# A change to a kernel

A Trainium2 kernel in raw Bass. Each change is traced through the code before it is run; then its result is given, and at the end why.

## The inputs

From the reference program:

~~~python
D_MODEL = 2048
BATCH = 1
SEQ = 256
DEPTH = 2
HEAD_DIM = 64
EPS = 1e-6
NEG = -1e30
A_WIDTH = D_MODEL // 2
A_BLOCKS = 16
A_BLOCK = A_WIDTH // A_BLOCKS
CONV_WIDTH = 4
RG_C = 8.0
B_HEADS = (D_MODEL // 2) // HEAD_DIM
B_WIDTH = B_HEADS * HEAD_DIM
DILATION_PAIRS = ((128, 1), (512, 4), (2048, 16))
EVEN_IN = 2 * A_WIDTH + 3 * B_WIDTH
EVEN_MIX = A_WIDTH + B_WIDTH
C_HEADS = D_MODEL // (2 * HEAD_DIM)
C_QK = HEAD_DIM
C_V = 2 * HEAD_DIM
ODD_IN = C_HEADS * (4 * C_QK + C_V)
ODD_MIX = C_HEADS * C_V
Q_BLOCK = 128
ROPE_THETA = 500000.0
ROT_DIM = HEAD_DIM // 4
D_FF = -(-8 * D_MODEL // (3 * 256)) * 256
N_EVEN = (DEPTH + 1) // 2
N_ODD = DEPTH // 2
kernel_name = "hybrid_rglru_dilated_diffattn_encoder"
~~~

The reference program's inputs, by name, type and shape:

~~~text
x: float32 [1, 256, 2048]
norm_mix_pre: float32 [2, 2048]
norm_mix_post: float32 [2, 2048]
norm_ffn_pre: float32 [2, 2048]
norm_ffn_post: float32 [2, 2048]
ev_w_in: float32 [1, 2048, 5120]
ev_conv_w: float32 [1, 4, 1024]
ev_conv_b: float32 [1, 1024]
ev_w_r: float32 [1, 2, 16, 64, 64]
ev_b_r: float32 [1, 2, 1024]
ev_w_i: float32 [1, 2, 16, 64, 64]
ev_b_i: float32 [1, 2, 1024]
ev_lam: float32 [1, 2, 1024]
ev_w_out: float32 [1, 2048, 2048]
od_w_in: float32 [1, 2048, 6144]
od_lam_q1: float32 [1, 64]
od_lam_k1: float32 [1, 64]
od_lam_q2: float32 [1, 64]
od_lam_k2: float32 [1, 64]
od_subln: float32 [1, 128]
od_w_out: float32 [1, 2048, 2048]
ffn_w_gate: float32 [2, 2048, 5632]
ffn_w_up: float32 [2, 2048, 5632]
ffn_w_down: float32 [2, 5632, 2048]
~~~

## The kernel

This version passes the check below. Parts that the changes do not touch are left out, as marked.

~~~python
import math
from contextlib import ExitStack
import numpy as np
import concourse.bass as bass
from concourse import mybir
F32 = mybir.dt.float32
F32R = mybir.dt.float32r
BF16 = mybir.dt.bfloat16
ALU = mybir.AluOpType
ACT = mybir.ActivationFunctionType
AX = mybir.AxisListType
P = 128
T = 256
NT = T // P
D = 2048
KC = 512
KT = KC // P
NC = D // KC
EPS = 1e-6
NEG = -1e30
HD = 64
SCALE = HD ** -0.5
ROT = HD // 4
AW = D // 2
AT = AW // P
CONV = 4
# ... lines 27 to 35 left out
XP = T + CONV - 1
PAR = 3 * 2 * AT + (CONV + 1) * AT
C_LAM, C_BR, C_BI, C_CW, C_CB = 0, 2 * AT, 4 * AT, 6 * AT, 6 * AT + CONV * AT
HEADS_OF_GROUP = 8
SERIES = 9
class Task:
    def __init__(self, kind, b=0, layer=None, slot=None, k=(0, KT), src=None, what=None, g=0, t=0, c=0, i=0,
                 n=0, u=0, s=0, head=0, head_free=0, v_group=0, evac=None):
        self.kind, self.b, self.layer = kind, b, layer
        self.slot, self.k = slot, k
        self.src, self.what = src, what
# ... lines 47 to 49 left out
        self.rope = 0
# ... lines 51 to 53 left out
    def __init__(self, u, kg, n, first, last, w, cb=0, region="h", layer=0):
        self.u, self.n, self.first, self.last, self.layer = u, n, first, last, layer
        self.w, self.kg, self.cb, self.lhs = w, kg, cb, (region, kg)
        self.recurrent = w == "ev_out" and kg < 2
        self.adds, self.starts = w in ("ev_out", "od_out", "down"), w != "down" and kg == 0
        self.pre, self.early, self.mid, self.post = [], [], [], []
# ... lines 60 to 64 left out
    def __init__(self, layer=0, tasks=None, peeled=None, loop=None, tail=None):
        self.layer, self.tasks, self.peeled, self.loop, self.tail = layer, tasks, peeled, loop, tail
def ahead(u, lead):
    return u + 1 + min(lead, 1 + max(u, 0) // 2)
# ... lines 69 to 77 stand in the diff
def mixer_slots(plan, layer):
    slots, evacs, b = [], {}, 2 * layer
    def unit(w, kg, cb, region, first, last):
        slots.append(plan.slot(w, kg, plan.n, first, last, cb=cb, region=region, layer=layer))
        plan.n += last
# ... lines 83 to 89 left out
    def put(slot, front=False, **what):
        task = Task(layer=layer, b=b, **what)
        slots[slot].post.insert(0, task) if front else slots[slot].post.append(task)
        return task
    for what, g, cb in order:
# ... lines 95 to 104 left out
        for cb in range(NC):
# ... lines 106 to 112 left out
        for kind, lag in (("s0", 0), ("pt", 1), ("pv", 2), ("s", 0)):
# ... lines 114 to 145 left out
        put(PAR_SLOT, kind="load_parameters")
# ... lines 147 to 151 left out
        put(KEYS_SLOT, kind="zero_keys")
# ... lines 153 to 155 left out
def half(slot, t, *between):
    if not between:
        return [Task("half", slot=slot, t=t)]
    return [Task("half", slot=slot, t=t, k=(0, 1)), *between, Task("half", slot=slot, t=t, k=(1, KT))]
def hi(u):
    return Task("hi", u=u)
def lo(u):
    return Task("lo", u=u)
def add_output(slot, t):
    return [Task("add_output", slot=slot, t=t)] if slot.adds else []
def run(slots):
    tasks = []
# ... lines 168 to 176 left out
def first_boundary(slots):
    update, turn, square = boundary_tasks(0)
    for c in range(NC - 1):
        slots[c].mid += [turn(c + 1, t) for t in range(NT)]
        chunks = [0, 1] if c == 0 else [c + 1]
        post = [square(c2, t) for c2 in chunks for t in range(NT)]
        if c + 2 < NC:
            post = [update(c + 2, t) for t in range(NT)] + post
# ... lines 185 to 190 left out
def boundary(b, before, after):
    update, turn, square = boundary_tasks(b)
    s0, s1, s2, s3 = before
    u = s0.u
    def y_square(slot, t):
        return Task("y_square", b, slot=slot, t=t)
    def rms_y(t):
        return Task("rms_y", b, t=t)
    def y_gain(c, t):
        return Task("y_gain", b, c=c, t=t)
    tasks = half(s0, 0) + [hi(u + 3), lo(u + 2)] + half(s1, 0) + add_output(s0, 0) + [y_square(s0, 0), y_gain(0, 0)]
# ... lines 202 to 204 left out
    tasks += [hi(u + 5), lo(u + 4)] if after else []
    tasks += add_output(s1, 1) + [y_square(s1, 1)] + half(s3, 0) + half(s2, 1)
    tasks += add_output(s3, 0) + [y_square(s3, 0), rms_y(0), update(0, 0)] + add_output(s2, 1)
    if not after:
        tasks += [y_gain(3, 0), update(1, 0), Task("store", c=0, t=0), y_square(s2, 1), update(2, 0), update(3, 0)]
        tasks += [Task("store", c=2, t=0), y_gain(1, 1), y_gain(2, 1)] + half(s3, 1) + add_output(s3, 1)
        tasks += [y_square(s3, 1), rms_y(1), y_gain(3, 1)]
        for c in (0, 2):
# ... lines 213 to 220 stand in the diff
    tasks += half(f, 1, turn(2, 0)) + [y_gain(3, 1), hi(u + 8), square(1, 1), update(3, 0), lo(u + 7)]
    tasks += half(g, 0, turn(2, 1)) + [hi(u + 9), update(3, 1), lo(u + 8)]
    tasks += half(g, 1, turn(3, 0)) + [square(2, 0), square(2, 1), square(3, 0)]
    tasks += half(h, 0, turn(3, 1)) + [square(3, 1), Task("rms_x", b), hi(u + 10), lo(u + 9)] + half(h, 1) + h.post
    return tasks
def number(plan, tasks):
    for task in tasks:
# ... lines 228 to 242 stand in the diff
            plan.pt[task.n] = task.e
        elif task.kind in ("rms_x", "rms_y"):
            task.stat, task.sq = plan.stats, plan.squares
            plan.stat[task.kind, task.b, task.t] = plan.stats
            plan.stats += 1
        elif task.kind in ("square", "y_square"):
# ... lines 249 to 256 stand in the diff
            task.stat = plan.stat["rms_x", task.b, 0]
        if task.kind == "update":
            if task.b:
                task.stat, task.update = plan.stat["rms_y", task.b, task.t], plan.updates
# ... lines 261 to 268 stand in the diff
        if task.kind == "s":
            task.prev_pt = plan.pt.get(task.n - 1)
        if task.kind == "half" and not task.slot.recurrent:
            region, kg = task.slot.lhs
            key = ("x", task.slot.b) if region == "h" else ("y", task.slot.layer)
            task.e = task.slot.block_e + task.t if task.slot.w == "down" else plan.ready[(*key, kg, task.t)]
def make_plan():
    plan, before = Plan(), None
    for layer in range(2):
# ... lines 278 to 287 left out
        tasks = (start + run(slots[NC:-NC]) + boundary(2 * layer + 1, slots[-NC:], head[:NC]) + run(head[NC:]))
        number(plan, tasks)
        plan.parts.append(Part(layer, tasks=tasks))
# ... lines 291 to 301 left out
        for t in range(NT):
            plan.read["tok", t] = plan.e - NT + t
        before = [plan.slot("down", 0, plan.n - NC + cb, True, True, cb=cb, region="y", layer=layer) for cb in range(NC)]
        for slot in before:
            slot.block_e = plan.e - NT
    tasks = boundary(4, before, [])
    number(plan, tasks)
    plan.parts.append(Part(tasks=tasks))
    return plan
# ... lines 311 to 317 stand in the diff
    x_rows = x[0].rearrange("(t p) d -> p t d", p=P)
    out_rows = out[0].rearrange("(t p) d -> p t d", p=P)
    with ExitStack() as ctx:
        def sb(name, shape, dt=F32):
            return ctx.enter_context(nc.sbuf_tensor(name, shape, dt))
        def sem(name):
            return ctx.enter_context(nc.semaphore(name))
# ... lines 325 to 327 left out
        xs = sb("xs", [P, NT, D])
# ... lines 329 to 333 left out
        tok = sb("tok", [P, NT, KC])
        stage = sb("stage", [P, NT, KC])
        gx = sb("gx", [P, max(AT * XP, D)])
        gq = sb("gq", [P, D])
# ... lines 338 to 344 left out
        ropes = sb("ropes", [P, NT, 4 * (ROT // 2)])
        ident = sb("ident", [P, P])
        sub_gain = sb("sub_gain", [P, CV])
        junk = sb("junk", [P, KC], BF16)
        par = sb("par", [P, PAR])
        rot = sb("rot", [P, 2, KC // HD, ROT])
        lqk = rot[:, :, :, :].rearrange("p a b c -> p (a b c)")
# ... lines 352 to 360 stand in the diff
        rg_x = [gq[:, 1024 + T * i:1024 + T * (i + 1)] for i in range(2)]
        rg_h = gq[:, 1536:2048].rearrange("p (d t) -> p d t", d=2)
        flat = yacc[:, :, :].rearrange("p t d -> p (t d)")
        halves = [flat[:, 2048 + 512 * i:2560 + 512 * i] for i in range(4)]
        for flat_buf in (qT[1][:, :, :].rearrange("p k t -> p (k t)"), kz_flat[:, KT * T:2 * KT * T]):
# ... lines 366 to 378 left out
        tp = [ctx.enter_context(nc.psum_tensor(f"tp{i}", [P, KT, P], F32)) for i in range(2)]
        sc = ctx.enter_context(nc.psum_tensor("sc", [P, 2, T], F32))
        pv = ctx.enter_context(nc.psum_tensor("pv", [P, 2, T], F32))
# ... lines 382 to 390 left out
        tp_done = sem("tp_done")
        tp_free = [sem(f"tp_free{i}") for i in range(2)]
        t_hi = sem("t_hi")
# ... lines 394 to 400 stand in the diff
        var_done = sem("var_done")
        var_part = sem("var_part")
# ... lines 403 to 409 stand in the diff
        s_done = sem("s_done")
        max_part = sem("max_part")
        nmx_done = sem("nmx_done")
# ... lines 413 to 423 left out
        zero_done = sem("zero_done")
# ... lines 425 to 442 left out
        def wait_event(eng, e):
            eng.wait_ge(tp_free[e % 2], e // 2 + 1)
# ... lines 445 to 448 left out
        def operand(lhs, hi, k, t):
            region, kg = lhs
            if region == "y" and kg < 2:
                src = y_hi if hi else y_lo
            else:
                src, kg = (h_hi if hi else h_lo), kg - 2 * (region == "y")
            return src[:, kg * KT + k, t * P:(t + 1) * P]
        def region_of(task):
            t = task.t
            if task.src == "x" or task.g >= 2:
# ... lines 459 to 466 stand in the diff
                for ks, landed_half in ((slice(0, KT // 2), first_landed), (slice(KT // 2, KT), landed[0])):
                    sp.dma_start(raw[0][:, ks, :], src.rearrange("(k p) n -> p k n", p=P)[:, ks, :]).then_inc(landed_half, 16)
            def load(u, src, it=0):
                if u >= RAW:
                    sp.wait_ge(lo_done, u - RAW + 1 + 12 * it)
                sp.dma_start(raw[u % RAW][:, :, :], src.rearrange("(k p) n -> p k n", p=P)).then_inc(landed[u % RAW], 16)
# ... lines 473 to 479 stand in the diff
                                 (C_BI, ev_b_i[0].rearrange("d (i p) -> (d i) p", p=P)),
                                 (C_CW, ev_conv_w[0].rearrange("j (i p) -> (j i) p", p=P)),
                                 (C_CB, ev_conv_b[0].rearrange("(i p) -> i p", p=P))):
                    sp.dma_start(packed[row:row + src.shape[0], :], src).then_inc(par_in, 16)
                for i, src in enumerate((od_lam_q1, od_lam_k1, od_lam_q2, od_lam_k2)):
                    sp.dma_start(lqk[:, HD * i:HD * (i + 1)], src[0].partition_broadcast(P)).then_inc(par_in, 16)
                sp.dma_start(sub_gain[:, :], od_subln[0].partition_broadcast(P)).then_inc(par_in, 16)
                sp.dma_start(logc[:, :, :], log_count.rearrange("(t p) k -> p t k", p=P)).then_inc(par_in, 16)
                sp.dma_start(ropes[:, :, :], rope.rearrange("(t p) k -> p t k", p=P)).then_inc(par_in, 16)
            def recurrence_weights(i):
                for j, w in enumerate((ev_w_r, ev_w_i)):
                    for half in range(2):
                        p0 = HD * half
                        sp.dma_start(rg_w[i % 2][p0:p0 + HD, 2 * j:2 * j + 2, p0:p0 + HD],
                                      w[0, :, 2 * i + half].rearrange("d e f -> e d f")).then_inc(rgw_in[i % 2], 16)
            def gains(b):
                if b == 1:
# ... lines 497 to 510 stand in the diff
                src = weights[slot.w][slot.layer][rows, slot.cb * KC:(slot.cb + 1) * KC]
                if slot.u:
# ... lines 513 to 518 stand in the diff
                if task.kind == "half" and task.t == 0 and task.k[0] == 0:
                    load_slot(task.slot)
                elif task.kind == "gains":
                    gains(task.b)
# ... lines 523 to 526 left out
                elif task.kind == "gate_weights":
                    if task.i < 2:
                        sp.wait_ge(zero_done, 3)
                    else:
                        sp.wait_ge(gates_done, task.i - 1)
                    recurrence_weights(task.i)
                elif task.kind == "store":
                    cols = slice(task.c * KC, (task.c + 2) * KC)
                    sp.wait_ge(upd_done, plan.update[4, task.c + 1, task.t] + 1)
                    sp.dma_start(out_rows[:, task.t, cols], xs[:, task.t, cols]).then_inc(stored, 16)
# ... lines 537 to 550 left out
            sp.wait_ge(stored, 16 * NC)
        @block.scalar
        def _(act):
            def first_half():
                act.wait_ge(first_landed, 16)
                act.activation(w_hi[0][:, 0:KT // 2, :], raw[0][:, 0:KT // 2, :], ACT.Copy).then_inc(first_hi, 1)
            def rest_of_first():
                act.wait_ge(landed[0], 16)
                act.activation(w_hi[0][:, KT // 2:KT, :], raw[0][:, KT // 2:KT, :], ACT.Copy).then_inc(hi_done, 1)
            def hi(u, it=0):
                act.wait_ge(landed[u % RAW], 16 * (u // RAW + 1) + 16 * (12 // RAW) * it)
                if u >= HI:
                    act.wait_ge(unit_done, u - HI + 1 + 12 * it)
                act.activation(w_hi[u % HI][:, :, :], raw[u % RAW][:, :, :], ACT.Copy).then_inc(hi_done, 1)
            def square(task):
                if task.sq:
                    act.wait_ge(sq_done, task.sq)
                if task.kind == "y_square":
# ... lines 569 to 575 stand in the diff
                    act.wait_ge(var_done, task.stat + 1)
                    c, src, sums = task.c, xs, ss_x
                act.activation(junk[:, :], src[:, task.t, c * KC:(c + 1) * KC], ACT.Square,
                               accum_out=sums[:, task.t, c:c + 1]).then_inc(sq_done, 1)
            def operand_hi(task):
                act.wait_ge(tp_done, task.e + 1)
                act.activation(region_of(task)[0], tp[task.e % 2][:, :, :], ACT.Copy).then_inc(t_hi, 1)
            def evac(task):
                slot, n = task.n % 2, task.n
                for t in range(NT):
                    wait_product(act, task.u, t)
                    if t == 0:
                        act.wait_ge(rstd_done, task.stat + 1)
                    if task.what == "v":
                        if task.head_free:
                            act.wait_ge(o_done, task.head_free)
                        dst = vb[task.g % 2][:, t, :]
                    else:
                        if task.stage_free[t] is not None:
                            act.wait_ge(tp_done, task.stage_free[t] + 1)
# ... lines 596 to 603 stand in the diff
                t0 = task.t * P
# ... lines 605 to 612 stand in the diff
                        act.wait_ge(o_done, task.evac.head_free)
                    if task.layer == 0 and task.g == 1:
                        act.wait_ge(rg_out, RG_OUT * AT)
# ... lines 616 to 618 left out
                    dst = (qT if task.src == "q" else kT)[task.g % 2][:, :, t0:t0 + P]
                act.activation(dst, tp[task.e % 2][:, :, :], ACT.Copy).then_inc(tp_free[task.e % 2], 1)
            def keys_transposed(task):
                t0, src = task.t * P, tp[task.e % 2]
                act.wait_ge(keys_zero, 2)
                for m in range(2):
                    rows = slice(HD * m, HD * (m + 1))
                    ins = act.activation(keys[task.g % 2][rows, :, m, t0:t0 + P], src[rows, :, :], ACT.Copy)
                ins.then_inc(tp_free[task.e % 2], 1)
            def softmax(task):
# ... lines 629 to 632 left out
                if task.layer == 0:
                    for t in range(NT):
                        ins = act.activation(prob[:, t, :], prob[:, t, :], ACT.Exp, scale=SCALE, bias=nmx[:, t:t + 1],
                                             accum_out=den[n % 2][:, t:t + 1])
                    ins.then_inc(exp_done, 1)
                else:
                    act.wait_ge(tp_done, task.prev_pt + 1)
                    for m in range(2):
                        ins = act.activation(prob[:, m, :], sc[:, m, :], ACT.Exp, scale=SCALE, bias=nmx[:, m:m + 1],
                                             accum_out=den[n % 2][:, m:m + 1])
                    ins.then_inc(exp_done, 1)
            def prob_transposed(task):
                n = task.n
                act.wait_ge(tp_done, task.e + 1)
# ... lines 647 to 650 left out
                cols = 2 * T if task.layer == 0 else T
                act.activation(flat_pt[:, 0:cols], flat_tp[:, 0:cols], ACT.Copy).then_inc(tp_free[task.e % 2], 1)
# ... lines 653 to 662 left out
            def parameters(i):
                if i == 0:
                    act.wait_ge(par_T, 1)
                    act.activation(par[:, :], sc[:, :, :].rearrange("p a b -> p (a b)")[:, 0:PAR], ACT.Copy).then_inc(par_sb, 1)
                elif i == 1:
                    act.wait_ge(prep_v, 1)
                    act.activation(poly[:, 0, :], poly[:, 1, :], ACT.Exp, scale=-1.0).then_inc(prep_a, 1)
                    act.wait_ge(prep_v, 4)
                    act.activation(lam_e, lam_s, ACT.Exp).then_inc(prep_a, 1)
            def gates(i):
# ... lines 673 to 678 left out
                for d in range(2):
                    col = AT * d + i
                    act.activation(r[:, d, :], sc[:, d, :], ACT.Tanh, scale=0.5, bias=par[:, C_BR + col:C_BR + col + 1]).then_inc(rg_act, 1)
                    act.activation(gate_i[:, d, :], pv[:, d, :], ACT.Tanh, scale=0.5, bias=par[:, C_BI + col:C_BI + col + 1]).then_inc(rg_act, 1)
                act.wait_ge(rg_act, RG_ACT * i + 4)
                for d in range(2):
                    col = AT * d + i
                    act.activation(a[:, d, :], r[:, d, :], ACT.Exp, scale=hc[:, 1, col:col + 1], bias=hc[:, 1, col:col + 1]).then_inc(rg_act, 1)
                    act.activation(tanh[:, d, :], r[:, d, :], ACT.Tanh, scale=hc[:, 0, col:col + 1], bias=hc[:, 0, col:col + 1]).then_inc(rg_act, 1)
# ... lines 688 to 691 left out
            def recurrence_hi(i):
                act.wait_ge(rg_out, RG_OUT * i + 1)
                act.activation(y_hi[:, i, :], rg_r[i % 2][:, 1, :], ACT.Copy).then_inc(rg_hi, 1)
            def task_of(task):
# ... lines 696 to 703 left out
                elif task.kind == "silu":
                    act.wait_ge(rstd_done, task.stat + 1)
                    silu(task.n, task.u, lambda t: act.wait_ge(tp_done, task.stage_free[t] + 1))
# ... lines 707 to 722 left out
            def silu(n, u, free, it=0):
                for t in range(NT):
                    wait_product(act, u, t, 12 * it)
                    free(t)
                    act.activation(stage[:, t, :], acc[n % 2][t][:, :], ACT.Silu, scale=rstd_x[:, t:t + 1]).then_inc(acc_free[n % 2][t], 1)
            def block_hi(base, it=0):
                for t in range(NT):
                    act.wait_ge(tp_done, base.e + t + 1 + NT * it)
                    act.activation(y_hi[:, 0:KT, t * P:(t + 1) * P], tp[t][:, :, :], ACT.Copy).then_inc(t_hi, 1)
# ... lines 732 to 747 left out
        def _(pe):
# ... lines 749 to 768 left out
            def transposes(e, pieces, off=0):
                if e >= 2:
                    pe.wait_ge(tp_free[e % 2], e // 2 + off)
                for dst, src in pieces:
                    ins = pe.transpose(dst, src, ident[:, :])
                ins.then_inc(tp_done, 1)
            def quarter(e, src, t):
                return [(tp[e % 2][:, k, :], src[:, t, k * P:(k + 1) * P]) for k in range(KT)]
            def task_of(task):
                if task.kind == "half":
                    slot = task.slot
                    if slot.recurrent:
                        pe.wait_ge(rg_out, RG_OUT * KT * (slot.kg + 1))
                    elif task.e is not None:
                        wait_event(pe, task.e)
# ... lines 784 to 791 stand in the diff
                        else:
                            pe.wait_ge(heads_done, task.g + 1)
                        src = tok
                    else:
                        src = stage
                        if task.src in ("q", "k"):
                            pe.wait_ge(rope_done, task.evac.rope + task.t + 1)
                        else:
                            wait_acc(pe, task.evac.n, task.t)
                    transposes(task.e, quarter(task.e, src, task.t))
                elif task.kind == "par" and task.i == 0:
                    pe.wait_ge(par_in, 16 * 12)
                    pe.transpose(sc[:, :, :].rearrange("p a b -> p (a b)")[:, 0:PAR], packed[0:PAR, :], ident[0:PAR, 0:PAR]).then_inc(par_T, 1)
                elif task.kind == "rg_gates":
                    i = task.i
                    pe.wait_ge(conv_done, i + 1)
# ... lines 808 to 816 left out
                elif task.kind in ("s0", "s"):
# ... lines 818 to 833 left out
                    if task.layer == 1:
                        kt, t = task.i // 2, task.i % 2
                        pe.matmul(sc[:, :, :].rearrange("p m t -> p (m t)"), q[:, kt, t * P:(t + 1) * P],
                                  keys[task.g % 2][:, kt, :, :].rearrange("p m t -> p (m t)"),
                                  start=True, stop=True).then_inc(s_done, 1)
                        return
                    r, kt, t = HD * (task.i % 2), task.i // 2, j
                    pe.matmul(sc[:, j, :], q[r:r + HD, kt, t * P:(t + 1) * P], k[r:r + HD, kt, :],
                              start=True, stop=True).then_inc(s_done if j else s0_done, 1)
# ... lines 843 to 872 left out
            for part in plan.parts:
# ... lines 874 to 881 left out
                def down(u, n, base, it=0):
                    for t in range(NT):
                        pe.wait_ge(tp_free[t], base.e // 2 + 1 + it)
# ... lines 885 to 896 left out
        def _(dve):
            def lo_first(ks):
                dve.tensor_tensor(w_lo[0][:, ks, :], raw[0][:, ks, :], w_hi[0][:, ks, :].bitcast(F32),
                                  ALU.subtract).then_inc(lo_done if ks.start else first_lo, 1)
            def lo(u, it=0):
                dve.wait_ge(hi_done, u + 1 + 12 * it)
                if u >= LO:
                    dve.wait_ge(unit_done, u - LO + 1 + 12 * it)
                dve.tensor_tensor(w_lo[u % LO][:, :, :], raw[u % RAW][:, :, :],
                                  w_hi[u % HI][:, :, :].bitcast(F32), ALU.subtract).then_inc(lo_done, 1)
# ... lines 907 to 912 stand in the diff
                else:
                    sums, var = ss_y[:, task.t, :], var_y[:, task.t:task.t + 1]
                dve.wait_ge(sq_done, task.sq)
                if task.stat >= 3:
                    dve.wait_ge(rstd_done, task.stat - 2)
                dve.tensor_reduce(var, sums, AX.X, ALU.add).then_inc(var_part, 1)
                dve.wait_ge(var_part, task.stat + 1)
                dve.tensor_scalar(var, var, 1.0 / D, EPS, ALU.mult, ALU.add).then_inc(var_done, 1)
            def update(task):
                if task.b == 0:
                    return
                if task.c == 0:
                    dve.wait_ge(rstd_done, task.stat + 1)
                dve.wait_ge(yg_done, task.m + 1)
                cols = slice(task.c * KC, (task.c + 1) * KC)
                r = xs[:, task.t, cols]
                dve.scalar_tensor_tensor(r, yacc[:, task.t, cols], rstd_y[:, task.t:task.t + 1], r,
                                         ALU.mult, ALU.add).then_inc(upd_done, 1)
            def add_output(n, u, cb, start, t, it=0):
                wait_product(dve, u, t, 12 * it)
                y, a = yacc[:, t, cb * KC:(cb + 1) * KC], acc[n % 2][t][:, :]
                if start:
                    dve.tensor_copy(y, a).then_inc(acc_free[n % 2][t], 1)
                else:
                    dve.tensor_tensor(y, a, y, ALU.add).then_inc(acc_free[n % 2][t], 1)
            def softmax(task):
                n = task.n
                dve.wait_ge(s_done, n + 1)
                if n:
                    dve.wait_ge(exp_done, n)
                if task.layer == 0:
                    if n:
                        dve.wait_ge(tp_done, task.prev_pt + 1)
                    for t in range(NT):
                        ins = dve.tensor_tensor_reduce(prob[:, t, :], sc[:, t, :], logc[:, t, :], 1.0, 3.0 * NEG,
                                                       ALU.add, ALU.max, mx[:, t:t + 1])
                    ins.then_inc(s_free, 1)
                    dve.wait_ge(s_free, n + 1)
                else:
                    dve.tensor_reduce(mx, sc[:, :, :], AX.X, ALU.max).then_inc(max_part, 1)
                    dve.wait_ge(max_part, n - 16 + 1)
                dve.tensor_scalar(nmx, mx, -SCALE, None, ALU.mult).then_inc(nmx_done, 1)
            def difference(task):
# ... lines 956 to 961 left out
                dve.tensor_tensor(rden[:, 1:2], rden[:, 1:2], nlam, ALU.mult).then_inc(att_part, 1)
                dve.tensor_scalar(prob[:, 0, :], prob[:, 0, :], rden[:, 0:1], None, ALU.mult).then_inc(att_part, 1)
                dve.wait_ge(att_part, k + 3)
                dve.scalar_tensor_tensor(prob[:, 0, :], prob[:, 1, :], rden[:, 1:2], prob[:, 0, :], ALU.mult, ALU.add).then_inc(att_done, 1)
            def values(task):
                n = task.n
                dve.wait_ge(pv_done, n + 1)
                for t in range(NT):
                    if task.i == 0 and task.tok_free[t] is not None:
                        dve.wait_ge(tp_done, task.tok_free[t] + 1)
                if task.layer == 0:
# ... lines 973 to 976 left out
                    for t in range(NT):
                        ins = dve.tensor_scalar(tok[:, t, task.i * HD:(task.i + 1) * HD], pv[:, 0, t * HD:(t + 1) * HD],
                                                rden[:, t:t + 1], None, ALU.mult)
                    ins.then_inc(o_done, 1)
                else:
                    hd, t = task.i // 2, task.i % 2
                    dve.tensor_copy(tok[:, t, hd * CV:(hd + 1) * CV], pv[:, 0, 0:CV]).then_inc(o_done, 1)
            def heads_mean(g):
                dve.wait_ge(sub_sq, HEADS_OF_GROUP * (g + 1))
                if g:
                    dve.wait_ge(sub_rstd, g)
                dve.tensor_scalar(sub_var, sub_ss, 1.0 / CV, EPS, ALU.mult, ALU.add).then_inc(sub_var_done, 1)
            def heads_scale(g):
                dve.wait_ge(sub_rstd, g + 1)
                for i in range(HEADS_OF_GROUP):
                    o = tok[:, i % 2, i // 2 * CV:(i // 2 + 1) * CV]
                    ins = dve.scalar_tensor_tensor(o, o, sub_r[:, i:i + 1], sub_gain[:, :], ALU.mult, ALU.mult)
                ins.then_inc(heads_done, 1)
            def decay(i):
                r, a, t = [buf[i % 2] for buf in (rg_r, rg_a, rg_t)]
                dve.wait_ge(rg_act, RG_ACT * (i + 1))
                dve.tensor_tensor(r[:, :, :], a[:, :, :], a[:, :, :], ALU.mult).then_inc(rg_decay, 1)
                dve.wait_ge(rg_decay, RG_DECAY * i + 1)
                dve.scalar_tensor_tensor(t[:, :, :], r[:, :, :], 1.0, t[:, :, :], ALU.add, ALU.mult).then_inc(rg_decay, 1)
            def scan(i):
                k = RG_SCAN * i
                gate_i, a, t = [buf[i % 2] for buf in (rg_i, rg_a, rg_t)]
                for d in range(2):
                    dve.scalar_tensor_tensor(gate_i[:, d, :], gate_i[:, d, :], 1.0, rg_x[i % 2], ALU.add, ALU.mult).then_inc(rg_scan, 1)
                dve.wait_ge(rg_scan, k + 2)
                dve.wait_ge(rg_root_done, i + 1)
                dve.scalar_tensor_tensor(gate_i[:, :, :], gate_i[:, :, :], 0.5, t[:, :, :], ALU.mult, ALU.mult).then_inc(rg_scan, 1)
# ... lines 1009 to 1011 left out
                dve.tensor_tensor_scan(rg_h[:, 0, :], a[:, 0, :], gate_i[:, 0, :], 0.0, ALU.mult, ALU.add).then_inc(rg_scan, 1)
                dve.tensor_tensor_scan(rg_h[:, 1, ::-1], a[:, 1, ::-1], gate_i[:, 1, ::-1], 0.0, ALU.mult, ALU.add).then_inc(rg_scan, 1)
            def recurrence_lo(i):
                r = rg_r[i % 2]
                dve.wait_ge(rg_scan, RG_SCAN * (i + 1))
                dve.tensor_tensor(r[:, 0, :], rg_h[:, 0, :], rg_h[:, 1, :], ALU.add).then_inc(rg_sum, 1)
                dve.wait_ge(rg_sum, i + 1)
                dve.tensor_tensor(r[:, 1, :], r[:, 0, :], geluT[:, i, :], ALU.mult).then_inc(rg_out, 1)
                dve.wait_ge(rg_hi, i + 1)
# ... lines 1021 to 1027 stand in the diff
                elif task.kind in ("rms_x", "rms_y"):
                    mean(task)
                elif task.kind == "lo":
                    if task.u:
                        lo(task.u)
# ... lines 1033 to 1038 left out
                elif task.kind == "add_output":
                    slot = task.slot
# ... lines 1041 to 1047 left out
                elif task.kind == "gate_up":
                    gate_up(task.n, task.n + 1, task.u, lambda t: dve.wait_ge(tp_done, task.tok_free[t] + 1))
# ... lines 1050 to 1064 left out
            def prep(ins):
                ins.then_inc(prep_v, 1)
# ... lines 1067 to 1099 left out
            def gate_up(n_gate, n_up, u, tok_free, it=0):
                for t in range(NT):
# ... lines 1102 to 1104 left out
                    dve.scalar_tensor_tensor(tok[:, t, :], acc[n_up % 2][t][:, :], rstd_x[:, t:t + 1], stage[:, t, :],
                                             ALU.mult, ALU.mult).then_inc(acc_free[n_up % 2][t], 1)
# ... lines 1107 to 1110 left out
            def body(base, start, it=0):
                block_lo(base, it)
                for i in range(12):
                    lo(base.u + i + LO_LEAD, it)
                    if i == 2 * NC - 1:
                        gate_up(base.n, base.n + 1, base.u + i, lambda t: dve.wait_ge(tp_done, base.e + t + 1 + NT * it), it)
# ... lines 1117 to 1129 left out
        def _(pool):
            pool.memset(minus_half, -0.5).then_inc(zero_done, 1)
            pool.wait_ge(zero_done, 1)
            def rsqrt(task):
                pool.wait_ge(var_done, task.stat + 1)
                dst, var = (rstd_x, var_x) if task.kind == "rms_x" else \
                    (rstd_y[:, task.t:task.t + 1], var_y[:, task.t:task.t + 1])
# ... lines 1137 to 1159 stand in the diff
                    wait_acc(pool, task.n, t)
                    if task.rope + t:
                        pool.wait_ge(rope_done, task.rope + t)
# ... lines 1163 to 1165 left out
                    heads = stage[:, t, :].rearrange("p (h e) -> p h e", e=HD)
# ... lines 1167 to 1170 left out
                    pool.tensor_tensor(rot[:, 0], heads[:, :, 0:ROT], per_head(0, ROT), ALU.mult).then_inc(rope_part, 1)
                    pool.tensor_tensor(rot[:, 1, :, 0:h2], heads[:, :, h2:ROT], per_head(ROT, ROT + h2), ALU.mult).then_inc(rope_part, 1)
                    pool.tensor_tensor(rot[:, 1, :, h2:ROT], heads[:, :, 0:h2], per_head(ROT + h2, 2 * ROT), ALU.mult).then_inc(rope_part, 1)
                    pool.wait_ge(rope_part, k + 3)
                    pool.tensor_tensor(heads[:, :, 0:ROT], rot[:, 0], rot[:, 1], ALU.add).then_inc(rope_done, 1)
            def convolve(i):
                k = (2 * CONV - 2) * i
                if i == 0:
                    pool.wait_ge(zero_done, 5)
# ... lines 1180 to 1183 left out
                for t in range(NT):
                    wait_event(pool, plan.ready["xr", 0, i // KT, t])
# ... lines 1186 to 1188 left out
                def tap(j, dst):
                    col = C_CW + AT * j + i
                    args = (par[:, col:col + 1], par[:, C_CB + i:C_CB + i + 1], ALU.mult, ALU.add) if j == 0 else \
                        (par[:, col:col + 1], None, ALU.mult)
                    pool.tensor_scalar(dst, xrT[:, i, j:j + T], *args).then_inc(conv_part, 1)
                tap(0, x_i)
                for j in range(1, CONV):
                    tap(j, tmp)
                    pool.wait_ge(conv_part, k + 2 * j)
                    pool.tensor_tensor(x_i, x_i, tmp, ALU.add).then_inc(conv_done if j == CONV - 1 else conv_part, 1)
# ... lines 1199 to 1212 stand in the diff
                elif task.kind == "evac" and task.what in ("q", "k"):
                    rotate(task)
                elif task.kind == "rg_conv":
                    convolve(task.i)
                elif task.kind == "zero_keys":
                    zero_keys()
# ... lines 1219 to 1230 stand in the diff
def log_counts():
    pairs = ((128, 1), (512, 4), (2048, 16))
    t, k = np.meshgrid(np.arange(T), np.arange(T), indexing="ij")
    count = sum(((t - k) % d == 0) & (abs(t - k) <= w // 2) for w, d in pairs)
    return np.where(count > 0, np.log(np.maximum(count, 1)) / SCALE, NEG).astype(np.float32)
def rope_tables():
    inv = np.float32(500000.0) ** (-np.arange(0, ROT, 2, dtype=np.float32) / np.float32(ROT))
# ... lines 1238 to 1240 left out
_INS = ["x", "norm_mix_pre", "norm_mix_post", "norm_ffn_pre", "norm_ffn_post", "ev_w_in", "ev_conv_w", "ev_conv_b",
        "ev_w_r", "ev_b_r", "ev_w_i", "ev_b_i", "ev_lam", "ev_w_out", "od_w_in", "od_lam_q1", "od_lam_k1",
        "od_lam_q2", "od_lam_k2", "od_subln", "od_w_out", "ffn_w_gate", "ffn_w_up", "ffn_w_down"]
def kernel(**inputs):
    import concourse.bacc as bacc
    from concourse.bass_utils import run_bass_kernel_spmd
    nc = bacc.Bacc("TRN2", target_bir_lowering=False, num_devices=1, dynamic_dma_scratch_size=SCRATCH)
    arrays = {name: np.ascontiguousarray(inputs[name]) for name in _INS}
# ... lines 1249 to 1254 stand in the diff
    trunk(nc, *args)
    result = run_bass_kernel_spmd(nc, [{f"in_{n}": a for n, a in arrays.items()}], core_ids=[0])
    return result.results[0]["out_0"]
~~~

## The check

Each version is built for the chip and then run in the instruction-level simulator with its race detector on. The run must end, and the outputs must be finite and agree with the reference within bounds. A version can fail by a data race, a semaphore race, a deadlock, NaN or inf, wrong values, a read of memory that it has not written, or a refusal by the build. The simulator fills memory that was never written with NaN and refuses most reads of bytes that still belong to an earlier tile. The race detector takes semaphore waits and drains, with what follows from them, as order. Queue order serves between TensorE's matmuls and transposes, except in the row-tile case below; on another engine it does not order a compute instruction's write after an earlier compute instruction's read, whatever the distance. It also counts as data races, when nothing orders them, two engines on one PSUM bank and 32-partition quadrant, reads included; two matmuls from different row tiles of one tiling mode into one bank and quadrant; and two Pool instructions in which different Q7 cores both read or both write the same 16 partitions, the cores being counted from each operand's start partition. A wait on an engine's compute instruction covers its earlier compute instructions. Most reads of SBUF or PSUM bytes last written under another tensor's name are refused, padding included.

## Change 1, to the kernel above

~~~diff
--- before.py
+++ after.py
@@ -69,9 +69,9 @@
 class Plan:
     def __init__(self):
         self.u = self.n = self.e = self.m = self.heads = self.ropes = 0
-        self.stats = self.squares = self.updates = self.gains = self.y_gains = 0
+        self.stats = self.squares = self.updates = self.y_gains = self.xm = 0
         self.ready, self.read, self.pt, self.parts = {}, {}, {}, []
-        self.stat, self.update, self.gained, self.y_gained = {}, {}, {}, {}
+        self.stat, self.update, self.squared, self.y_gained = {}, {}, {}, {}
     def slot(self, w, kg, n, first, last, **where):
         self.u += 1
         return Slot(self.u - 1, kg, n, first, last, w, **where)
@@ -213,8 +213,8 @@
             tasks += [update(c, 1), update(c + 1, 1), Task("store", c=c, t=1)]
         return tasks
     e, f, g, h = after
-    tasks += [hi(u + 6), update(1, 0), y_square(s2, 1)] + half(s3, 1) + add_output(s3, 1)
-    tasks += [turn(0, 0), y_square(s3, 1), rms_y(1), y_gain(1, 1), lo(u + 5), update(0, 1)]
+    tasks += [hi(u + 6), update(1, 0), y_square(s2, 1)] + half(s3, 1, turn(0, 0)) + add_output(s3, 1)
+    tasks += [y_square(s3, 1), rms_y(1), y_gain(1, 1), lo(u + 5), update(0, 1)]
     tasks += half(e, 0, turn(1, 0)) + [hi(u + 7), update(1, 1)]
     tasks += half(f, 0, turn(0, 1)) + [y_gain(2, 1), square(0, 0), update(2, 0)]
     tasks += half(e, 1, turn(1, 1)) + [y_gain(3, 0), square(1, 0), square(0, 1), lo(u + 6), update(2, 1)]
@@ -228,15 +228,17 @@
         if task.kind == "T":
             task.e = plan.e
             plan.e += 1
-            buffer = "tok" if task.src == "tok" or (task.src == "x" and task.g % 2 == 0) else "stage"
-            plan.read[buffer, task.t] = task.e
+            if task.src != "x":
+                plan.read["tok" if task.src == "tok" else "stage", task.t] = task.e
             key = {"x": ("x", task.b), "tok": ("y", task.layer)}.get(task.src, (task.src, task.layer))
             plan.ready[(*key, task.g, task.t)] = task.e
-            if task.src in ("x", "tok"):
+            if task.src == "tok":
                 task.m = plan.m
                 plan.m += 1
             if task.src == "x":
-                task.gained = plan.gained[task.b, task.g, task.t]
+                task.m = plan.xm
+                task.update = plan.update.get((task.b, task.g, task.t))
+                plan.xm += KT
         elif task.kind == "pt":
             task.e = plan.e
             plan.e += 1
@@ -249,8 +251,10 @@
             task.sq, task.update = plan.squares, plan.update.get((task.b, task.c, task.t))
             task.stat = plan.stat.get(("rms_x", task.b - 1, 0))
             plan.squares += 1
+            if task.kind == "y_square":
+                plan.squared[task.b, task.slot.cb, task.t] = plan.squares
         elif task.kind == "y_gain":
-            task.sq, task.gained = plan.squares, plan.y_gains
+            task.sq = plan.squared[task.b, task.c, task.t]
             plan.y_gained[task.b, task.c, task.t] = plan.y_gains
             plan.y_gains += 1
         if task.kind in ("evac", "silu"):
@@ -261,8 +265,6 @@
                 task.m = plan.y_gained[task.b, task.c, task.t]
                 plan.update[task.b, task.c, task.t] = plan.updates
                 plan.updates += 1
-            task.gained = plan.gained[task.b, task.c, task.t] = plan.gains
-            plan.gains += 1
         if task.kind in ("evac", "update", "pv", "s", "silu", "gate_up"):
             task.tok_free = [plan.read.get(("tok", t)) for t in range(NT)]
             task.stage_free = [plan.read.get(("stage", t)) for t in range(NT)]
@@ -311,7 +313,7 @@
 def trunk(nc, x, norm_mix_pre, norm_mix_post, norm_ffn_pre, norm_ffn_post,
           ev_w_in, ev_conv_w, ev_conv_b, ev_w_r, ev_b_r, ev_w_i, ev_b_i, ev_lam, ev_w_out,
           od_w_in, od_lam_q1, od_lam_k1, od_lam_q2, od_lam_k2, od_subln, od_w_out,
-          ffn_w_gate, ffn_w_up, ffn_w_down, log_count, rope, identity, out):
+          ffn_w_gate, ffn_w_up, ffn_w_down, log_count, rope, identity, pre_T, out):
     plan = make_plan()
     weights = {"ev_in": [ev_w_in[0]], "ev_out": [ev_w_out[0]], "od_in": [None, od_w_in[0]],
                "od_out": [None, od_w_out[0]], "gate": ffn_w_gate, "up": ffn_w_up, "down": ffn_w_down}
@@ -352,9 +354,10 @@
         hc = sb("hc", [P, 2, 2 * AT])
         poly = sb("poly", [P, 4, 2 * AT])
         small = sb("small", [P, 72])
+        pre = sb("pre", [P, 4, D // P])
         kz_flat = kz[:, :, :, :].rearrange("p k m t -> p (k m t)")
         kT = [kz_flat[:, KT * T * i:KT * T * (i + 1)].rearrange("p (k t) -> p k t", k=KT) for i in range(2)]
-        pre_gain, post_gain = gx[:, 0:D], gq[:, :]
+        post_gain = gq[:, :]
         keys = [gx[:, 0:D].rearrange("p (k m t) -> p k m t", k=KT, m=2), kz]
         xrT = gx[:, 0:AT * XP].rearrange("p (i t) -> p i t", i=AT)
         rg_w = [gq[:, 512 * i:512 * (i + 1)].rearrange("p (g f) -> p g f", g=4) for i in range(2)]
@@ -394,7 +397,9 @@
         x_in = [sem(f"x_in{c}") for c in range(NC)]
         ident_in = sem("ident_in")
         par_in = sem("par_in")
-        gain_in = [sem(f"gain_in{i}") for i in range(2)]
+        gain_in = sem("gain_in")
+        pre_in = sem("pre_in")
+        x_hi = sem("x_hi")
         rgw_in = [sem(f"rgw_in{i}") for i in range(2)]
         stored = sem("stored")
         sq_done = sem("sq_done")
@@ -403,7 +408,6 @@
         rstd_done = sem("rstd_done")
         yg_done = sem("yg_done")
         upd_done = sem("upd_done")
-        xg_done = sem("xg_done")
         rope_part = sem("rope_part")
         rope_done = sem("rope_done")
         s0_done = sem("s0_done")
@@ -459,8 +463,6 @@
                 kt = KT * (task.g if task.src == "x" else task.g - 2)
                 return [b[:, kt:kt + KT, t * P:(t + 1) * P] for b in (h_hi, h_lo)]
             return [b[:, KT * task.g:KT * (task.g + 1), t * P:(t + 1) * P] for b in (y_hi, y_lo)]
-        def x_buffer(c):
-            return tok if c % 2 == 0 else stage
         @block.sync
         def _(sp):
             def load_first(src):
@@ -473,7 +475,6 @@
             def input_chunk(c):
                 cols = slice(c * KC, (c + 1) * KC)
                 sp.dma_start(xs[:, :, cols], x_rows[:, :, cols]).then_inc(x_in[c], 16)
-                sp.dma_start(pre_gain[:, cols], norm_mix_pre[0, cols].partition_broadcast(P)).then_inc(x_in[c], 16)
             def load_parameters():
                 for row, src in ((C_LAM, ev_lam[0].rearrange("d (i p) -> (d i) p", p=P)),
                                  (C_BR, ev_b_r[0].rearrange("d (i p) -> (d i) p", p=P)),
@@ -497,14 +498,8 @@
                     sp.wait_ge(rg_out, RG_OUT * AT)
                 else:
                     sp.wait_ge(yg_done, 8 * (b - 1))
-                    sp.wait_ge(xg_done, 8 * b)
-                if b == 3:
-                    sp.wait_ge(s_done, 16 + 3 * HEADS_OF_GROUP)
                 post = norm_mix_post[b // 2] if b % 2 else norm_ffn_post[b // 2 - 1]
-                sp.dma_start(post_gain, post.partition_broadcast(P)).then_inc(gain_in[0], 16)
-                if b < 4:
-                    pre = norm_ffn_pre[b // 2] if b % 2 else norm_mix_pre[b // 2]
-                    sp.dma_start(pre_gain, pre.partition_broadcast(P)).then_inc(gain_in[1], 16)
+                sp.dma_start(post_gain, post.partition_broadcast(P)).then_inc(gain_in, 16)
             def load_slot(slot):
                 block = NF - 1 if slot.w == "down" else slot.kg
                 rows = slice(block * KC, (block + 1) * KC)
@@ -513,6 +508,7 @@
                     load(slot.u, src)
                 else:
                     input_chunk(0)
+                    sp.dma_start(pre[:, :, :], pre_T).then_inc(pre_in, 16)
                     sp.dma_start(ident[:, :], identity).then_inc(ident_in, 16)
                     load_first(src)
             def task_of(task):
@@ -569,7 +565,7 @@
                     wait_acc(act, task.slot.n, task.t)
                     c, src, sums = task.slot.cb, yacc, ss_y
                 elif task.b == 0:
-                    act.wait_ge(x_in[task.c], 32)
+                    act.wait_ge(x_in[task.c], 16)
                     c, src, sums = task.c, xs, ss_x
                 else:
                     act.wait_ge(upd_done, task.update + 1)
@@ -596,8 +592,19 @@
                         dst = stage[:, t, :]
                     func = ACT.Gelu_apprx_tanh if task.what == "gate" else ACT.Copy
                     act.activation(dst, acc[slot][t][:, :], func, scale=rstd_x[:, t:t + 1]).then_inc(acc_free[slot][t], 1)
+            def input_hi(task):
+                act.wait_ge(pre_in, 16)
+                act.wait_ge(tp_done, task.e + 1)
+                dst = region_of(task)[0]
+                for k in range(KT):
+                    kt = KT * task.g + k
+                    act.activation(dst[:, k, :], tp[task.e % 2][:, k, :], ACT.Copy,
+                                   scale=pre[:, task.b, kt:kt + 1]).then_inc(x_hi, 1)
             def transposed(task):
-                if task.src in ("x", "tok"):
+                if task.src == "x":
+                    input_hi(task)
+                    return
+                if task.src == "tok":
                     operand_hi(task)
                     return
                 act.wait_ge(tp_done, task.e + 1)
@@ -605,8 +612,6 @@
                 if task.src == "gate":
                     dst = geluT[:, KT * task.g:KT * (task.g + 1), t0:t0 + P]
                 elif task.src == "xr":
-                    if task.g == 0 and task.t == 0:
-                        act.wait_ge(xg_done, 8)
                     dst = xrT[:, KT * task.g:KT * (task.g + 1), CONV // 2 + t0:CONV // 2 + t0 + P]
                 else:
                     if task.evac.head_free:
@@ -784,8 +789,11 @@
                     product(slot.u, slot.n, slot.lhs, slot.first, slot.last, task.t, task.k)
                 elif task.kind == "T":
                     if task.src == "x":
-                        pe.wait_ge(xg_done, task.gained + 1)
-                        src = x_buffer(task.g)
+                        if task.b:
+                            pe.wait_ge(upd_done, task.update + 1)
+                        else:
+                            pe.wait_ge(x_in[task.g], 16)
+                        src = xs[:, :, task.g * KC:(task.g + 1) * KC]
                     elif task.src == "tok":
                         if task.layer == 0:
                             pe.wait_ge(o_done, task.head + 1)
@@ -907,6 +915,14 @@
             def operand_lo(e, m, hi_ap, lo_ap, it=0):
                 dve.wait_ge(t_hi, m + 1 + NT * it)
                 dve.tensor_tensor(lo_ap, tp[e % 2][:, :, :], hi_ap.bitcast(F32), ALU.subtract).then_inc(tp_free[e % 2], 1)
+            def input_lo(task):
+                hi_ap, lo_ap = region_of(task)
+                for k in range(KT):
+                    kt = KT * task.g + k
+                    dve.wait_ge(x_hi, task.m + k + 1)
+                    ins = dve.scalar_tensor_tensor(lo_ap[:, k, :], tp[task.e % 2][:, k, :], pre[:, task.b, kt:kt + 1],
+                                                   hi_ap[:, k, :].bitcast(F32), ALU.mult, ALU.subtract)
+                ins.then_inc(tp_free[task.e % 2], 1)
             def mean(task):
                 if task.kind == "rms_x":
                     sums, var = ss_x, var_x
@@ -1021,7 +1037,9 @@
                 dve.tensor_tensor(y_lo[:, i, :], r[:, 1, :], y_hi[:, i, :].bitcast(F32), ALU.subtract).then_inc(rg_out, 1)
             def task_of(task):
                 if task.kind == "T":
-                    if task.src in ("x", "tok"):
+                    if task.src == "x":
+                        input_lo(task)
+                    elif task.src == "tok":
                         operand_lo(task.e, task.m, *region_of(task))
                 elif task.kind == "update":
                     update(task)
@@ -1137,23 +1155,10 @@
                 pool.tensor_tensor(dst, var, minus_half[:, 0:dst.shape[-1]], ALU.pow).then_inc(rstd_done, 1)
             def y_gain(task):
                 pool.wait_ge(sq_done, task.sq)
-                pool.wait_ge(gain_in[0], 16 * task.b)
+                pool.wait_ge(gain_in, 16 * task.b)
                 cols = slice(task.c * KC, (task.c + 1) * KC)
                 y = yacc[:, task.t, cols]
                 pool.tensor_tensor(y, y, post_gain[:, cols], ALU.mult).then_inc(yg_done, 1)
-            def gained(task):
-                if task.b == 4:
-                    return
-                if task.b == 0:
-                    pool.wait_ge(x_in[task.c], 32)
-                else:
-                    pool.wait_ge(upd_done, task.update + 1)
-                    pool.wait_ge(gain_in[1], 16 * task.b)
-                last = (task.stage_free if task.c % 2 else task.tok_free)[task.t]
-                if last is not None:
-                    pool.wait_ge(tp_done, last + 1)
-                cols = slice(task.c * KC, (task.c + 1) * KC)
-                pool.tensor_tensor(x_buffer(task.c)[:, task.t, :], xs[:, task.t, cols], pre_gain[:, cols], ALU.mult).then_inc(xg_done, 1)
             def rotate(task):
                 for t in range(NT):
                     k = 3 * (task.rope + t)
@@ -1199,14 +1204,11 @@
                     if j < CONV - 1:
                         pool.wait_ge(conv_part, k + 2 * j + 1)
             def zero_keys():
-                pool.wait_ge(xg_done, 8 * 3)
                 pool.wait_ge(s_done, 16)
                 for buf in keys:
                     pool.memset(buf[:, :, :, :], 0.0).then_inc(keys_zero, 1)
             def task_of(task):
-                if task.kind == "update":
-                    gained(task)
-                elif task.kind == "y_gain":
+                if task.kind == "y_gain":
                     y_gain(task)
                 elif task.kind in ("rms_x", "rms_y"):
                     rsqrt(task)
@@ -1219,12 +1221,10 @@
                 elif task.kind == "heads":
                     pool.wait_ge(sub_var_done, task.g + 1)
                     pool.tensor_tensor(sub_r, sub_var, minus_half, ALU.pow).then_inc(sub_rstd, 1)
-                if task.kind == "update" and task.b == 0 and task.c == NC - 1 and task.t == NT - 1:
-                    for i in range(2):
-                        pool.memset(rg_w[i], 0.0).then_inc(zero_done, 1)
-                    pool.wait_ge(xg_done, 8)
-                    pool.memset(xrT[:, :, 0:CONV // 2], 0.0).then_inc(zero_done, 1)
-                    pool.memset(xrT[:, :, CONV // 2 + T:XP], 0.0).then_inc(zero_done, 1)
+            for i in range(2):
+                pool.memset(rg_w[i], 0.0).then_inc(zero_done, 1)
+            pool.memset(xrT[:, :, 0:CONV // 2], 0.0).then_inc(zero_done, 1)
+            pool.memset(xrT[:, :, CONV // 2 + T:XP], 0.0).then_inc(zero_done, 1)
             for part in plan.parts:
                 for task in part.tasks or ():
                     task_of(task)
@@ -1249,6 +1249,8 @@
     arrays["log_count"] = log_counts()
     arrays["rope"] = rope_tables()
     arrays["identity"] = np.eye(P, dtype=np.float32)
+    pre = np.stack([arrays["norm_mix_pre"], arrays["norm_ffn_pre"]], axis=1)
+    arrays["pre_T"] = np.ascontiguousarray(pre.reshape(4, D // P, P).transpose(2, 0, 1))
     args = [nc.dram_tensor(f"in_{n}", a.shape, mybir.dt.from_np(a.dtype), kind="ExternalInput").ap()
             for n, a in arrays.items()]
     args.append(nc.dram_tensor("out_0", arrays["x"].shape, F32, kind="ExternalOutput").ap())
~~~

### Trace

1. The diff in order.
- Plan: `gains` and `gained` go; `xm` and `squared` arrive.
- boundary: `turn(0, 0)` moves into `half(s3, 1, ...)`.
- number: an x transpose no longer records a read of tok or stage, and takes `m` from `plan.xm` in steps of KT plus the index of its update. `y_gain` takes its own square's count.
- trunk: new input `pre_T`, SBUF tensor `pre` [128, 4, 16]; `pre_gain` (in gx) goes.
- Semaphores: one `gain_in`, new `pre_in` and `x_hi`, no `xg_done`.
- sync: one DMA per input chunk, shorter waits in `gains`, a load of `pre`.
- scalar: `x_in` wait 32 becomes 16; `input_hi` makes four activations per transpose from tp; the xrT wait goes.
- PE: x transposes read xs.
- vector: `input_lo`, four operations from tp.
- Pool: `gained` goes, the wait in `zero_keys` shrinks, the memsets of rg_w and xrT move to the start.
- kernel: builds `pre_T`.

2. Layout of `pre`. `np.stack(..., axis=1)` of two [2, 2048] arrays gives [2, 2, 2048], reshaped to (4, 16, 128) and transposed to (128, 4, 16). Row b = 1 is layer 0 ffn and b = 2 is layer 1 mix, as the removed `norm_ffn_pre[b // 2] if b % 2 else norm_mix_pre[b // 2]` chose. For g = 2, k = 1, kt = 9 covers columns 1152 to 1279, which is column g*512 + k*128. The dict order ends identity, pre_T, and the signature ends `identity, pre_T, out`. The values match.

3. Who writes `pre` before its readers? SP loads it with `.then_inc(pre_in, 16)`; ACT does `act.wait_ge(pre_in, 16)`. The DVE has no such wait, but its `dve.wait_ge(x_hi, ...)` follows an ACT instruction issued behind that one. The chain closes it. The tensor adds 256 bytes per partition.

4. Are x transposes behind their data? For b = 0, `pe.wait_ge(x_in[task.g], 16)` meets the one DMA left in the chunk. For b = 1, `update(0, 0)` stands before `turn(0, 0)`, `update(1, 0)` before `turn(1, 0)` in `half(e, 0, ...)`, `update(3, 1)` before `turn(3, 1)`; so `plan.update.get` finds an index each time and `upd_done` >= index + 1 is met by the DVE's ordered increments. The next boundary's write to xs waits on yg_done, which follows products made from these transposes, so the write comes after the PE reads.

5. Does moving `turn(0, 0)` hang? PE does k 0 of s3, t = 1, then waits for update(0, 0), which needs rms_y(0). That needs the y_squares of t = 0, whose halves all stand earlier. The DVE reaches update(0, 0) before this transpose's `input_lo`, and nothing between them needs the second part of `half(s3, 1)`. As for h_hi, the transpose writes t = 0 columns while that half reads t = 1 columns, and halves with t = 0 precede it on PE. No cycle, no overlap.

6. Removed waits on gx and gq. xrT is gx and no longer shares with a gain, so the ACT wait on `xg_done` has no object. The Pool memsets of rg_w and xrT now run first; `zero_done` reaches 1, then 3, then 5, which `sp.wait_ge(zero_done, 3)` and `pool.wait_ge(zero_done, 5)` meet in order. Could `zero_keys` overwrite gx while convolve still reads it? It waits `s_done` 16; the second group's operands are written by ACT after `act.wait_ge(rg_out, RG_OUT * AT)`, which follows all eight convolutions. Closed. In `gains`, `yg_done` 8*(b-1) protects gq.

7. tok and stage reuse. `gate_up` uses `task.tok_free[t] + 1` and silu `task.stage_free[t] + 1` without a None test. Layer 0 has by then transposed tok heads and staged q and k, so both are integers. ACT's layer 1 stage writes follow the DVE's last stage reads through acc_free, PE transposes, down products and updates.

8. `y_gain` with its own square: `plan.squared[b, c, t]` is stored after the increment, so the Pool waits until that ACT square has read yacc. Printed y_gains stand behind their y_squares; lines 202 to 204 are left out.

9. The evacuation itself. `tp` is `[P, KT, P]` fp32, 4 * 128 * 4 = 2048 bytes per partition: exactly one bank, all four quadrants. ACT reads `tp[task.e % 2][:, k, :]` for k = 0 to 3, each with `.then_inc(x_hi, 1)`, with no wait between them. The DVE does `dve.wait_ge(x_hi, task.m + k + 1)` and reads the same tp chunk k. Is ACT finished with the bank when the DVE begins?

10. First transpose, m = 0, e = 0. ACT k = 0 completes, x_hi = 1. The DVE passes its wait for 1 and reads tp[0][:, 0, :]; ACT meanwhile issues k = 1 on tp[0][:, 1, :], and may have k = 2 and 3 still to run. The DVE's k = 0 is ordered after ACT's k = 0 only; nothing orders it against ACT's k = 1, 2, 3. Same in a middle trip: m = 16, k = 1, the wait is x_hi >= 18, while ACT's 19th and 20th are open. Only k = 3, waiting for m + 4, has ACT behind it. Chunks being disjoint does not help: the Trainium skill's PSUM page says a ScalarE read beside a VectorE read of one bank and quadrant raises the collision even at disjoint columns, and that colliding reads mostly return wrong data.

11. Does another line order them? `tp_free` is raised by the DVE only after its last operation and guards PE alone. The DVE's other waits precede this task. The old `operand_lo` waited on `t_hi`, raised by one activation over the whole tile, so the two engines took turns; that order is gone for x. At operand level `scalar_tensor_tensor` has one PSUM input and SBUF others, and the activation scale is a [128, 1] pointer, so both are legal.

12. Weighing. Layout, waits on xs, gx, gq, tok and stage, and the moved turn all hold. The bank shared by ACT and the DVE in `input_hi` and `input_lo` is unordered at every x transpose from the first on, and the detector counts two engines on one bank and quadrant, reads included. The forecast is a data race in the tp bank at the opening transposes.

Verdict before the run: it fails with a data race (chance of passing: 4 in 100).

### Result

The version failed with a data race.

~~~text
PsumBankConflict: PSUM bank conflict (core 0): DVE READ(tp0) and the earlier Activation READ(tp0) both use PSUM bank 4, partitions 0-31, and nothing orders them: the earlier instruction is Activation instruction #5 and engine DVE is only synchronized with Activation instructions through #2.
Prior Instruction I-658 : ACT Activation out=[dt.float32r@h_hi_set+768:[[4096, 128], [1, 128]]] in=[dt.float32@tp0_set+384:[[512, 128], [1, 128]], 0, dt.float32@pre_set+3:[[64, 128], [1, 1]], 0] func=ActivationFunctionType.Copy  update:S[x_hi]++1
Current Instruction I-9448 : DVE TensorScalarPtr wait:S[x_hi]>=1 out=[dt.float32r@h_lo_set:[[4096, 128], [1, 128]]] in=[dt.float32@tp0_set:[[512, 128], [1, 128]], dt.float32@pre_set:[[64, 128], [1, 1]], dt.float32@h_hi_set:[[4096, 128], [1, 128]]] op0=AluOpType.mult reverse0=False op1=AluOpType.subtract reverse1=False apply_transpose=False is_tensor_scalar_addr=False is_scalar_tensor_tensor=True is_tensor_tensor_scan=False negate_second_output=False 
~~~

## Trying a fix

Step 10 found this fault: the DVE read of `tp0_set` waits only for `x_hi` >= 1, covering Activation #2, while Activation #5 (offset 384, k = 3) reads PSUM bank 4. A repair must put all KT activations behind the first DVE read.

~~~diff
--- before.py
+++ after.py
@@ -918,7 +918,7 @@
             def input_lo(task):
                 hi_ap, lo_ap = region_of(task)
+                dve.wait_ge(x_hi, task.m + KT)
                 for k in range(KT):
                     kt = KT * task.g + k
-                    dve.wait_ge(x_hi, task.m + k + 1)
                     ins = dve.scalar_tensor_tensor(lo_ap[:, k, :], tp[task.e % 2][:, k, :], pre[:, task.b, kt:kt + 1],
                                                    hi_ap[:, k, :].bitcast(F32), ALU.mult, ALU.subtract)
~~~

Each x transpose owns KT counts of `x_hi`, so `task.m + KT` is reached exactly when its fourth activation ends; the first DVE read then follows every ACT read of that bank. ACT needs nothing from this `input_lo` to finish those four, so no cycle arises, and `tp_free` still comes last. No space or count changes. The remaining risk is a later fault hidden by the first, in left-out lines or in reuse of gx, stage or tok; the printed waits appear to cover these. Chance of passing: 85 in 100.

The patched version passed the check.

The run confirms that one wait for `task.m + KT` before the loop passes the check; the patched version was not run on a chip. The patch cures the fault: since the four chunks of a transpose share one bank and ACT reads them without a wait for the DVE, each DVE read has to follow all four activations. The try's sentence that a repair "must put all KT activations behind the first DVE read" words the order the wrong way round, since the patch puts the first DVE read after the activations, and its "must" is too strict, since a repair in which the two engines waited for each other between pieces would order the bank too. It gives up the overlap of `input_lo` with later activations of the same transpose. The four scaled activations, the reads of xs and `pre` stay.

## Why change 1 failed

Two engines may not use one PSUM bank and 32-partition quadrant without order between them, reads and disjoint columns included; the check and the PSUM page agree on this. Before the change, `operand_hi` read the whole tile in one activation, and `operand_lo` waited for its `t_hi`. A chip could be harmed too, where the two reads overlap in time. This kernel was not run on one.

The trace in hindsight. Steps 9 to 11 decided it, and step 10 named the right pair of engines at the right transpose; its middle trip recounts too, 16 + 1 + 1 = 18.

Step 11's "guards PE alone" is too broad: the Pool's `convolve` also waits on `tp_free` through `wait_event`, though neither wait orders ACT against the DVE within one transpose.

Step 8 rested partly on left-out lines, as it says. Step 5 did so without saying it: "halves with t = 0 precede it on PE" needs s2's half, which is not printed there. Step 7's stage ordering leans on chains that are only partly printed. The patched version keeps the order and the waits that steps 5, 7 and 8 rest on and passes, which settles those doubts for the check, not for a chip.

To carry over. When two engines work on one PSUM bank and quadrant in pieces with a semaphore count per piece, check that every access of the one is ordered before or after every access of the other, reads included and whatever columns they touch.
